# A change to a kernel

A Trainium2 kernel in raw Bass. Each change is traced through the code before it is run; then its result is given, and at the end why.

## The inputs

From the reference program:

~~~python
D_MODEL = 1024
BATCH = 1
SEQ = 256
DEPTH = 2
DEC_BATCH = 1
DEC_SEQ = 256
PAST_LEN = 128
GRID_W = 64
D_FF = 2816
N_EVEN = (DEPTH + 1) // 2
N_ODD = DEPTH // 2
EPS = 1e-6
POOL_WIDTH = D_MODEL // 2
POOL_GROUPS = 4
POOL_GROUP_W = POOL_WIDTH // POOL_GROUPS
POOL_WINDOWS = (2, 4, 8, 16)
HYENA_WIDTH = D_MODEL // 2
HYENA_BANDS = 16
HYENA_EMB = 1 + 2 * HYENA_BANDS
HYENA_FILTER_HIDDEN = 64
HYENA_SHORT = 3
HYENA_MOD_SHIFT = 0.05
HYENA_DECAY_TARGET = 1e-2
HYENA_FAST_DECAY_PCT = 0.3
HYENA_SLOW_DECAY_PCT = 1.5
AB_IN = POOL_WIDTH + 3 * HYENA_WIDTH
AB_OUT = POOL_WIDTH + HYENA_WIDTH
N_HEADS = 16
HEAD_DIM = D_MODEL // N_HEADS
NA_MAX_ROWS = 8
NA_COLS = 16
kernel_name = "hybrid_pool_hyena_natten_encoder"
~~~

The reference program's inputs, by name, type and shape:

~~~text
x_prompt: float32 [1, 256, 1024]
x_sample: float32 [1, 256, 1024]
norm_g: float32 [2, 3, 1024]
ffn_w_gate: float32 [2, 2, 1024, 2816]
ffn_w_up: float32 [2, 2, 1024, 2816]
ffn_w_down: float32 [2, 2, 2816, 1024]
w_in_ab: float32 [1, 1024, 2048]
pool_w: float32 [1, 4, 128, 128]
pool_scale: float32 [1, 512]
short_w: float32 [1, 3, 1536]
short_b: float32 [1, 1536]
filt_w1: float32 [1, 33, 64]
filt_b1: float32 [1, 64]
filt_w2: float32 [1, 64, 64]
filt_b2: float32 [1, 64]
filt_w3: float32 [1, 64, 64]
filt_b3: float32 [1, 64]
filt_freq: float32 [1, 64]
filt_w_out: float32 [1, 64, 1024]
filt_deltas: float32 [1, 1024]
hyena_bias: float32 [1, 512]
w_out_ab: float32 [1, 1024, 1024]
w_qkv: float32 [1, 1024, 3072]
q_norm_g: float32 [1, 64]
k_norm_g: float32 [1, 64]
rpb: float32 [1, 16, 15, 31]
w_o: float32 [1, 1024, 1024]
~~~

## The kernel

This version passes the check below. Parts that the changes do not touch are left out, as marked.

~~~python
from contextlib import ExitStack
import numpy as np
import concourse.bass as bass
from concourse import mybir
F32 = mybir.dt.float32
F32R = mybir.dt.float32r
ACT = mybir.ActivationFunctionType
ALU = mybir.AluOpType
AX = mybir.AxisListType
P = 128
D = 1024
KD = D // P
FF = 2816
KF = FF // P
SEQ = 256
NSEQ = 2
TOK = NSEQ * SEQ
TT = TOK // P
EPS = 1e-6
HEADS = 16
HD = 64
# ... lines 22 to 28 left out
HW = 512
KH = HW // P
# ... lines 31 to 34 left out
MAGIC = 1.5 * 2.0 ** 23
TWO_PI = 2.0 * np.pi
PI_A = 6.28125
PI_B = float(np.float32(np.round((TWO_PI - PI_A) * 2.0 ** 21) / 2.0 ** 21))
PI_C = float(np.float32(TWO_PI - PI_A - PI_B))
SIN_MAX = 3.1415925
# ... lines 41 to 47 stand in the diff
        self.per = slots
        self.gper = len(groups_at)
    def unit(self, i, j):
        return self.unit0 + self.per * i + j
    def group(self, i, j):
        return self.group0 + self.gper * i + self.groups_at.index(j)
def plan():
    up = lambda n: Phase(f"up{n}", KF // 2, 4, KD, [0, 1, 2, 3])
    down = lambda n: Phase(f"down{n}", KD // 2, 4, KF // 2, [1, 3])
# ... lines 57 to 63 stand in the diff
        group += ph.iters * ph.gper
        for s in range(ph.slots):
            uses[s] += ph.iters
        ph.next = phases[n + 1] if n + 1 < len(phases) else None
    return phases
def build_trunk(nc, a, y_prompt, y_sample):
    phases = plan()
    by = {ph.name: ph for ph in phases}
    NEXT_NORM = {"down0": 1, "w_out": 2, "down1": 3, "down2": 4, "w_o": 5}
# ... lines 73 to 85 stand in the diff
            return where.enter_context(nc.sbuf_tensor(name, shape, dt))
        def sem(name):
            return ctx.enter_context(nc.semaphore(name))
        x = sb("x", [P, KD, TOK])
        xh = sb("xh", [P, KD, TOK], F32R)
        xl = sb("xl", [P, KD, TOK], F32R)
        raw = [sb(f"raw{s}", [P, KF // 2, P]) for s in range(4)]
        wh = [sb(f"wh{s}", [P, KF // 2, P], F32R) for s in range(2)]
        wl = [sb(f"wl{s}", [P, KF // 2, P], F32R) for s in range(2)]
        rbc = sb("rbc", [P, TOK])
        sqacc = sb("sqacc", [P, TOK])
        sqtmp = sb("sqtmp", [P, 2, TOK])
        ga = [sb(f"ga{s}", [P, TOK]) for s in range(2)]
# ... lines 99 to 107 stand in the diff
        ident = cst[:, C_ID:C_ID + P]
        def region(rows):
            own = ExitStack()
            got = [sb(*r, where=own) for r in rows]
# ... lines 112 to 118 stand in the diff
        icnt = sb("icnt", [P, 4, SEQ], where=own)
        kf = sb("kf", [P, 2, 2, HW], where=own)
        x0 = sb("x0", [P, KH, TOK], where=own)
        ppad = sb("ppad", [P, 4, NSEQ, PROW], where=own)
        win = [sb(f"win{s}", [P, NSEQ, PROW], where=own) for s in range(2)]
# ... lines 124 to 145 left out
        bank = [ctx.enter_context(nc.psum_tensor(f"bank{b}", [P, TOK], F32)) for b in range(8)]
        raw_in = [sem(f"raw_in{s}") for s in range(4)]
        const_in, vec_in, filt_in, out_in = sem("const_in"), sem("vec_in"), sem("filt_in"), sem("out_in")
        x_in = [sem(f"x_in{s}") for s in range(TT)]
        mix_in, toep_in, braw_in = sem("mix_in"), sem("toep_in"), sem("braw_in")
        high, low, unit_done, evac = sem("high"), sem("low"), sem("unit_done"), sem("evac")
# ... lines 152 to 159 stand in the diff
        pad_done, win_step, pooled = sem("pad_done"), sem("win_step"), sem("pooled")
        kf_mm, kf_done, u_mm, prod_done, spec_done = (sem("kf_mm"), sem("kf_done"), sem("u_mm"), sem("prod_done"),
                                                      sem("spec_done"))
        mix_mm, inv_mm, gated, ah_done, al_done = (sem("mix_mm"), sem("inv_mm"), sem("gated"), sem("ah_done"),
                                                   sem("al_done"))
        s_mm, s_used, mx_done, exp_done, rs_done, p_done = (sem("s_mm"), sem("s_used"), sem("mx_done"), sem("exp_done"),
                                                            sem("rs_done"), sem("p_done"))
        t_mm, t_done, oh_done, ol_done = sem("t_mm"), sem("t_done"), sem("oh_done"), sem("ol_done")
        sqq_done, sqk_done, ms_mm, ms_std, kw_done = (sem("sqq_done"), sem("sqk_done"), sem("ms_mm"), sem("ms_std"),
                                                      sem("kw_done"))
# ... lines 170 to 178 stand in the diff
        def unit_bank(ph, i, j):
            if ph.name == "qkv":
                return (0, 1, 2 if isinstance(i, int) and i == 0 else 0)[j]
# ... lines 182 to 209 stand in the diff
                    with sp.Fori(0, ph.iters) as i:
                        load(ph, i)
        def early(ph, i, j):
            return ph.name == "w_o" and isinstance(i, int) and i == 0 and j == 2
        def split_place(ph, i, j):
# ... lines 215 to 221 left out
        def split_high(act, ph, i, j):
            if ph is None:
                return
            w, r = split_place(ph, i, j)
            act.wait_ge(raw_in[r], 16 * (ph.uses0[r] + 1 + i))
            back = 2 if early(ph, i, j) else 1
            act.wait_ge(unit_done, ph.unit(i, j) - back + UNIT_CREDIT)
            act.activation(wh[w][:, 0:ph.kt, :], raw[r][:, 0:ph.kt, :], ACT.Copy).then_inc(high, 1)
        def split_low(dve, ph, i, j):
            if ph is None:
                return
            w, r = split_place(ph, i, j)
            dve.wait_ge(high, ph.unit(i, j) + 1)
            dve.tensor_tensor(wl[w][:, 0:ph.kt, :], raw[r][:, 0:ph.kt, :], wh[w][:, 0:ph.kt, :].bitcast(F32),
                              ALU.subtract).then_inc(low, 1)
        def chunk_base(norm):
            return KD * norm
# ... lines 239 to 245 stand in the diff
                first = 1
            if ph.iters - 1 > first:
                with eng.Fori(first, ph.iters - 1) as i:
                    body(i, False)
            body(ph.iters - 1, True)
# ... lines 251 to 258 stand in the diff
            act.dma_start(fw3[:, :], a["filt_w3"][0]).then_inc(filt_in, 16)
            def residual(ph, i, j, norm):
                d = out_chunk(ph, i, j)
                act.wait_ge(evac, ph.group(i, j) + 1 + EVAC_CREDIT)
                settle(act)
                residual_parts(norm, d, j // 2 % 2 if ph.name.startswith("down") else j % 2)
            def residual_parts(norm, d, parity):
                act.activation(xh[:, bass.ds(d, 1), :], x[:, bass.ds(d, 1), :], ACT.Copy,
                               scale=col(V_NORM + norm * KD + d)).then_inc(xh_done, 1)
                act.activation(sqtmp[:, parity, :], x[:, bass.ds(d, 1), :], ACT.Square).then_inc(sq_done, 1)
            def norm_std(norm):
                act.wait_ge(mean_mm, norm + 1)
                act.activation(rbc[:, :], bank[7][:, :], ACT.Sqrt, bias=cst[:, C_EPS:C_EPS + 1]).then_inc(std_done, 1)
            def evacuate(ph, i, j):
                if ph.name.startswith("up"):
                    f = 2 * i + j // 2
                    g, u = ga[j // 2], ua[j // 2]
                    if j % 2 == 0:
                        act.wait_ge(evac, ph.group(i, j) + 1 + EVAC_CREDIT)
                        act.activation(g[:, :], g[:, :], ACT.Silu).then_inc(silu_done, 1)
                    else:
                        act.wait_ge(h_done, KF * ffn_of[ph.name] + f + 1)
                        settle(act)
                        act.activation(hh[:, bass.ds(f, 1), :], u[:, :], ACT.Copy).then_inc(hh_done, 1)
                elif ph.name in NEXT_NORM:
                    if j in ph.groups_at:
# ... lines 285 to 299 stand in the diff
                        dst = x0[:, bass.ds(i, 1), :] if j == 2 else ua[j][:, :]
                        act.wait_ge(evac, ph.group(i, j) + 1 + EVAC_CREDIT)
                        settle(act)
                        act.activation(dst, ga[j % 2][:, :], ACT.Identity, bias=col(V_SB + at),
                                       scale=col(V_SW + 3 * KH + at)).then_inc(conv_done, 1)
                    else:
                        act.wait_ge(ut_mm, i + 1)
# ... lines 307 to 321 stand in the diff
                act.dma_start(bias_dram[:, :, r * GRID_W:(r + 1) * GRID_W].rearrange("q h c -> h q c"), src)\
                   .then_inc(toep_in, 16)
            def attention(p, projects, attends, last):
                ph = by["qkv"]
                if projects:
                    if attends:
                        act.wait_ge(mask_done, p)
# ... lines 329 to 337 left out
                    act.wait_ge(evac, ph.group(p, 0) + 1 + EVAC_CREDIT)
                    act.activation(sqq[:, :], qt[:, :], ACT.Square).then_inc(sqq_done, 1)
# ... lines 340 to 345 left out
                def probs_t(h):
                    n = 4 * (p - 1) + h
                    act.wait_ge(t_mm, n + 1)
                    act.wait_ge(pv_mm, n - 1 + VALUE_CREDIT)
                    act.activation(pt[:, h % 2, :, :], bank[2 if h % 2 else 6][:, :].rearrange("p (k q) -> p k q", k=2), ACT.Copy)\
                       .then_inc(t_done, 1)
# ... lines 352 to 354 left out
                if projects:
                    split_high(act, *ahead(ph, p, 1, last))
                    act.wait_ge(evac, ph.group(p, 1) + 1 + EVAC_CREDIT)
                    act.activation(sqk[:, :], kt[:, :], ACT.Square).then_inc(sqk_done, 1)
# ... lines 359 to 408 left out
            for ph in phases:
                if ph.name == "w_in":
                    act.wait_ge(unit_done, ph.unit0 + UNIT_CREDIT)
                    act.dma_start(absd[:, :], a["filt_deltas"].to_broadcast([P, 2 * HW])).then_inc(mix_in, 16)
# ... lines 413 to 418 left out
                if ph.name == "down0":
                    for j in range(4):
                        split_high(act, *ahead(ph, 0, j, False))
                        evacuate(ph, 0, j)
                        if j < 3:
                            act.wait_ge(f_step, 6 * (j + 1))
                            act.activation((fh if j < 2 else h3)[:, :], fa[:, :], ACT.Sin).then_inc(f_sin, 1)
# ... lines 426 to 434 left out
                def decays():
# ... lines 436 to 438 left out
                    for t in range(2):
                        act.activation(decay[:, t, :, :].rearrange("p a c -> p (a c)"), absd[:, :], ACT.Exp,
                                       scale=cst[:, C_T + t:C_T + t + 1]).then_inc(dec_done, 1)
                phase_loop(act, ph, main_body(ph), after_first=decays if ph.name == "w_in" else None)
                if ph.name == "w_in":
                    for n in range(4):
                        act.wait_ge(kf_mm, n + 1)
                        act.activation(kf[:, n // 2, n % 2, :], bank[4 + n][:, :], ACT.Copy).then_inc(kf_done, 1)
                    for g in range(4):
                        act.wait_ge(mix_mm, g + 1)
                        act.activation(ah[:, g, :], bank[g][:, :], ACT.Copy,
                                       scale=col(V_PSCALE + g)).then_inc(ah_done, 1)
# ... lines 451 to 471 stand in the diff
                s = 6 * n
                dve.wait_ge(f_mm, n + 1)
                dve.tensor_scalar(fa[:, :], bank[6][0:HID, 0:SEQ], col(V_B1 + n, HID), col(V_FREQ, HID),
                                  ALU.add, ALU.mult).then_inc(f_step, 1)
                dve.wait_ge(f_step, s + 1)
                dve.tensor_scalar(fk[:, :], fa[:, :], 1.0 / TWO_PI, MAGIC, ALU.mult, ALU.add).then_inc(f_step, 1)
                dve.wait_ge(f_step, s + 2)
                dve.tensor_scalar(fk[:, :], fk[:, :], MAGIC, None, ALU.subtract).then_inc(f_step, 1)
                for m, part in enumerate((PI_A, PI_B, PI_C)):
                    dve.wait_ge(f_step, s + 3 + m)
                    ins = dve.scalar_tensor_tensor(out=fa[:, :], in0=fk[:, :], scalar=-part, in1=fa[:, :],
                                                   op0=ALU.mult, op1=ALU.add)
                    if m < 2:
                        ins.then_inc(f_step, 1)
                    else:
                        ins.then_inc(f_clamp, 1)
                dve.wait_ge(f_clamp, n + 1)
                dve.tensor_scalar(fa[:, :], fa[:, :], SIN_MAX, -SIN_MAX, ALU.min, ALU.max).then_inc(f_step, 1)
            def part_low(norm, d):
                dve.wait_ge(xh_done, chunk_base(norm) + d + 1)
                dve.scalar_tensor_tensor(out=xl[:, bass.ds(d, 1), :], in0=x[:, bass.ds(d, 1), :],
                                         scalar=col(V_NORM + norm * KD + d), in1=xh[:, bass.ds(d, 1), :].bitcast(F32),
# ... lines 494 to 501 stand in the diff
                dve.reciprocal(rbc[:, :], rbc[:, :]).then_inc(rbc_done, 1)
                dve.wait_ge(rbc_done, 2 * norm + 1)
            def sums_cleared(norm):
                dve.memset(sqacc[:, :], 0.0).then_inc(rbc_done, 1)
                dve.wait_ge(rbc_done, 2 * norm + 2)
            def scaled(ph, i, j, out, b, shape=None):
                dve.wait_ge(unit_done, ph.unit(i, j) + 1 + UNIT_CREDIT)
# ... lines 509 to 511 left out
                dve.tensor_tensor(out, src, r, ALU.mult).then_inc(evac, 1)
            def evacuate(ph, i, j):
                if ph.name.startswith("up"):
# ... lines 515 to 517 left out
                    if j % 2:
                        dve.wait_ge(silu_done, n + f + 1)
                        dve.wait_ge(evac, ph.group(i, j) + 1 + EVAC_CREDIT)
# ... lines 521 to 524 left out
                elif ph.name == "w_in":
# ... lines 526 to 539 left out
                    dve.scalar_tensor_tensor(out=dst[:, :, 1:SEQ], in0=src[:, :, 0:SEQ - 1], scalar=col(V_SW + at),
                                             in1=dst[:, :, 1:SEQ], op0=ALU.mult, op1=ALU.add).then_inc(tap_done, 1)
                    dve.wait_ge(tap_done, 2 * n + 1)
                    dve.scalar_tensor_tensor(out=dst[:, :, 0:SEQ - 1], in0=src[:, :, 1:SEQ],
                                             scalar=col(V_SW + 6 * KH + at), in1=dst[:, :, 0:SEQ - 1],
                                             op0=ALU.mult, op1=ALU.add).then_inc(tap_done, 1)
                    if j == 1:
                        dve.wait_ge(tap_done, 2 * n + 2)
                        dve.tensor_tensor(up[:, :], ua[0][:, :], ua[1][:, :], ALU.mult).then_inc(u_done, 1)
                elif j in ph.groups_at:
                    d = out_chunk(ph, i, j)
                    parity = j // 2 % 2 if ph.name.startswith("down") else j % 2
# ... lines 552 to 570 stand in the diff
                    s, a_ = h // 2, h % 2
                    n = 4 * (p - 1) + h
                    dve.wait_ge(s_mm, n + 1)
                    for t in range(2):
                        dve.scalar_tensor_tensor(out=sc[:, h, t, :], in0=bank[4 + h % 2][:, t * SEQ:(t + 1) * SEQ],
                                                 scalar=rqk[:, 0, 2 * s + t, a_:a_ + 1],
                                                 in1=bmask[:, a_, (2 - 2 * t) * GRID_W:(6 - 2 * t) * GRID_W],
                                                 op0=ALU.mult, op1=ALU.add).then_inc(s_used, 1)
                    dve.wait_ge(s_used, 2 * (n + 1) + SCORE_CREDIT)
# ... lines 580 to 598 left out
                if attends:
                    dve.wait_ge(mask_done, p)
# ... lines 601 to 713 left out
        def _(pe):
# ... lines 715 to 731 left out
            def unit(ph, i, j, waits=None, hooks={}, ks=None):
                w = split_place(ph, i, j)[0]
                half = ph.name.startswith("down")
                first = not half or j % 2 == 0
                ends = j in ph.groups_at
                hi, lo = ((hh, hl) if half else (ah, al) if ph.name == "w_out" else (oh, ol) if ph.name == "w_o"
                          else (xh, xl))
                b = unit_bank(ph, i, j)
                ks = ks or range(ph.kt)
                if ks[0] == 0:
                    pe.wait_ge(low, ph.unit(i, j) + 1 + LOW_CREDIT)
                if ks[0] == 0 and first and (ph.name == "qkv" or isinstance(i, int) and i == 0 and j == 0):
                    pe.wait_ge(*bank_read(ph, i, j))
                after = None
                if ph.name != "qkv" and ends:
                    after = bank_read(ph, i + (j + 1) // ph.per, (j + 1) % ph.per)
                for k in ks:
                    if k in hooks:
                        hooks[k]()
                    if waits and waits[k]:
                        pe.wait_ge(*waits[k])
                    last = three(bank[b][:, :], w, k, b, hi, lo, k + (KF // 2 if half and j % 2 else 0),
                                 start=first and k == 0, stop=ends and k == ph.kt - 1,
                                 between=after if k == ph.kt - 1 else None)
                if ks[-1] == ph.kt - 1:
                    last.then_inc(unit_done, 1)
            def norm_mean(norm):
# ... lines 759 to 779 stand in the diff
                pe.matmul(bank[6][0:HID, 0:SEQ], w[:, :], z[:, :], start=True, stop=True).then_inc(f_mm, 1)
            def turn_u(i):
                pe.wait_ge(u_done, i + 1)
                if not isinstance(i, int) or i > 0:
                    pe.wait_ge(ut_done, i)
                    pe.wait_ge(filt_done, 4)
# ... lines 786 to 797 stand in the diff
                    n = 4 * (p - 1) + 2 * s
                    pe.wait_ge(s_used, 2 * n + SCORE_CREDIT)
                    for t in range(2):
                        at = s * SEQ + t * P
                        for a_ in range(2):
                            rows, out = slice(a_ * HD, (a_ + 1) * HD), bank[4 + a_][:, t * SEQ:(t + 1) * SEQ]
# ... lines 804 to 808 left out
                def turn(h):
                    n = 4 * (p - 1) + h
                    pe.wait_ge(p_done, 2 * n + 2)
                    pe.wait_ge(t_done, n - 1 + TURN_CREDIT)
# ... lines 813 to 817 left out
                def values(pair, h):
                    s, a_ = h // 2, h % 2
                    n = 4 * pair + h
                    pe.wait_ge(t_done, n + 1 + TURN_CREDIT)
# ... lines 822 to 825 left out
                    last.then_inc(pv_mm, 1)
# ... lines 827 to 868 left out
                if not projects:
                    ph, ks = by["w_o"], range(KD - 1)
                    parts = [(ol_done, k + 1 + OUT_CREDIT) for k in range(KD)]
                    unit(ph, 0, 0, waits=parts, ks=ks, hooks={1: leftovers, 2: first_scores, 6: lambda: scores(1)})
                    pe.wait_ge(evac, ph.group0 - 1 + EVAC_CREDIT)
                    unit(ph, 0, 1, ks=ks, hooks={0: lambda: (turn(0), turn(1)), 3: first_values,
                                                 4: lambda: (turn(2), turn(3)), 5: lambda: second_values(p - 1)})
                    for j in range(2):
                        unit(ph, 0, j, waits=parts, ks=[KD - 1])
                    return
                if not attends:
                    unit(ph, 0, 0, waits=[(xl_done, chunk_base(4) + k + 1) for k in range(KD)])
# ... lines 881 to 892 left out
            for ph in phases:
                name = ph.name
                if name == "qkv":
                    attention(0, True, False, False)
                    attention(1, True, True, False)
                    with pe.Fori(2, PAIRS) as p:
                        attention(p, True, True, False)
                    continue
# ... lines 901 to 913 stand in the diff
                        rest = range(2, ph.per)
                    elif name.startswith("down"):
                        done = KF * ffn_of[name]
                        unit(ph, 0, 0, waits=[(hl_done, done + KF - 2)] + [None] * (KF // 2 - 1))
                        unit(ph, 0, 1, waits=[None] * (KF // 2 - 2) + [(hl_done, done + KF - 1), (hl_done, done + KF)],
                             hooks=hooks_at(0, 1))
                        rest = range(2, ph.per)
                    else:
                        if name == "w_o":
                            attention(PAIRS, False, True, False)
                            rest = range(2, ph.per)
                        else:
                            unit(ph, 0, 0, waits=[(al_done, k + 1) for k in range(KD)])
                            rest = range(1, ph.per)
                    for j in rest:
                        unit(ph, 0, j, hooks=hooks_at(0, j))
                    if name == "w_in":
                        turn_u(0)
                        pe.wait_ge(mix_in, 16 * 7)
                        for n in range(4):
                            t, half = n // 2, n % 2
# ... lines 935 to 938 left out
                def body(i, last, ph=ph, name=name):
                    for j in range(ph.per):
                        unit(ph, i, j, hooks=hooks_at(i, j))
                    if name == "w_in":
                        turn_u(i)
# ... lines 944 to 951 stand in the diff
                        cs, m = n // 2, n % 2
                        if n == 3:
                            pe.wait_ge(ut_done, KH)
                        for t in range(2):
                            last = pe.matmul(bank[4 + n][:, :], dft[:, cs, t, m * P:(m + 1) * P],
# ... lines 957 to 969 left out
                    pe.wait_ge(evac, ph.group0 + 4 * KH + EVAC_CREDIT)
                    for g in range(4):
                        pe.wait_ge(pooled, g + 1)
                        pe.matmul(bank[g][:, :].rearrange("p (s t) -> p s t", s=NSEQ), poolw[:, g, :],
                                  ppad[:, g, :, PAD:PAD + SEQ], start=True, stop=True).then_inc(mix_mm, 1)
                    pe.wait_ge(prod_done, 16)
                    for c in range(KH):
                        for s in range(NSEQ):
                            if c == 0:
                                pe.wait_ge(spec_done, 4 * (s + 1))
                            for k in range(4):
                                last = pe.matmul(bank[4 + c][:, s * SEQ:(s + 1) * SEQ],
                                                 spec[:, s, k // 2, k % 2, c * P:(c + 1) * P], idft[:, k, :],
                                                 start=(k == 0), stop=(k == 3))
# ... lines 984 to 995 stand in the diff
            pool.wait_ge(mix_in, 16 * 7)
            step = 0
            for g, w in enumerate(WINDOWS):
                if g:
                    pool.wait_ge(pooled, g)
                pool.wait_ge(evac, ph.group(g, 3) + 1 + EVAC_CREDIT)
                src, lo, hi = ppad[:, g, :, :], 0, PROW
                for n in range(g + 1):
# ... lines 1004 to 1006 left out
                    pool.tensor_tensor(dst[:, :, lo:hi], src[:, :, lo - back:hi - back], src[:, :, lo + ahead_:hi + ahead_],
                                       ALU.add).then_inc(win_step, 1)
# ... lines 1009 to 1026 left out
            def mask(p, attends):
# ... lines 1028 to 1030 left out
                pool.tensor_tensor(bmask[:, :, :].rearrange("p h (r c) -> p (h r) c", c=GRID_W),
                                   braw[:, :, :].rearrange("p h (r c) -> p (h r) c", c=GRID_W),
                                   cst[:, C_MASK:C_MASK + GRID_W].unsqueeze(1).to_broadcast([P, 12, GRID_W]), ALU.add)\
                    .then_inc(mask_done, 1)
            def low_parts(p):
# ... lines 1036 to 1038 left out
                pool.tensor_tensor(kl[:, :], kt[:, :], kh[:, :].bitcast(F32), ALU.subtract).then_inc(kl_done, 1)
# ... lines 1040 to 1044 left out
def constants():
# ... lines 1046 to 1068 left out
    return {"c_small": small, "c_dft": dft, "c_z": np.ascontiguousarray(z.T.astype(np.float32))}
_INS = ["x_prompt", "x_sample", "norm_g", "ffn_w_gate", "ffn_w_up", "ffn_w_down", "w_in_ab", "pool_w", "pool_scale",
        "short_w", "short_b", "filt_w1", "filt_b1", "filt_w2", "filt_b2", "filt_w3", "filt_b3", "filt_freq",
        "filt_w_out", "filt_deltas", "hyena_bias", "w_out_ab", "w_qkv", "q_norm_g", "k_norm_g", "rpb", "w_o"]
def parameter_rows(g):
# ... lines 1074 to 1090 stand in the diff
~~~

## The check

Each version is built for the chip and then run in the instruction-level simulator with its race detector on. The run must end, and the outputs must be finite and agree with the reference within bounds. A version can fail by a data race, a semaphore race, a deadlock, NaN or inf, wrong values, a read of memory that it has not written, or a refusal by the build. The simulator fills memory that was never written with NaN and refuses most reads of bytes that still belong to an earlier tile.

## Change 1, to the kernel above

~~~diff
--- before.py
+++ after.py
@@ -41,7 +41,7 @@
 C_ID, C_HEAD, C_EPS, C_T, C_MASK, C_ALL = 0, 128, 130, 131, 133, 197
 V_NORM, V_PSCALE, V_SW, V_SB, V_GQ, V_GK, V_B1, V_FREQ, V_ALL = 0, 48, 52, 88, 100, 101, 102, 105, 106
 UNIT_CREDIT, EVAC_CREDIT, LOW_CREDIT = 2, 2, 3
-SCORE_CREDIT, TURN_CREDIT, VALUE_CREDIT, OUT_CREDIT, COPY_CREDIT, STORE_CREDIT = 4, 2, 2, 1, 1, 16
+SCORE_CREDIT, TURN_CREDIT, VALUE_CREDIT, OUT_CREDIT = 4, 2, 2, 1
 class Phase:
     def __init__(self, name, iters, slots, ktiles, groups_at):
         self.name, self.iters, self.slots, self.kt, self.groups_at = name, iters, slots, ktiles, groups_at
@@ -57,7 +57,7 @@
     phases = [up(0), down(0), Phase("w_in", KH, 4, KD, [0, 1, 2, 3]), Phase("w_out", 2, 4, KD, [0, 1, 2, 3]),
               up(1), down(1), up(2), down(2), Phase("qkv", PAIRS, 3, KD, [0, 1, 2]),
               Phase("w_o", 2, 4, KD, [0, 1, 2, 3]), up(3), down(3)]
-    unit, group, uses = 0, KD, [0] * 4
+    unit, group, uses = 0, 0, [0] * 4
     for n, ph in enumerate(phases):
         ph.unit0, ph.group0, ph.uses0 = unit, group, list(uses)
         unit += ph.iters * ph.per
@@ -73,13 +73,8 @@
     NEXT_NORM["down1"] = 3
     NORM_OF = {"up0": 0, "w_in": 1, "up1": 2, "up2": 3, "qkv": 4, "up3": 5}
     ffn_of = {"up0": 0, "down0": 0, "up1": 1, "down1": 1, "up2": 2, "down2": 2, "up3": 3, "down3": 3}
-    wg = a["ffn_w_gate"].rearrange("l j (k p) f -> (l j) p k f", p=P)
-    wu = a["ffn_w_up"].rearrange("l j (k p) f -> (l j) p k f", p=P)
-    wd = a["ffn_w_down"].rearrange("l j (k p) d -> (l j) p k d", p=P)
-    w_in = a["w_in_ab"].rearrange("o (k p) f -> (o p) k f", p=P)
-    w_out = a["w_out_ab"].rearrange("o (k p) f -> (o p) k f", p=P)
-    w_qkv = a["w_qkv"].rearrange("o (k p) f -> (o p) k f", p=P)
-    w_o = a["w_o"].rearrange("o (k p) f -> (o p) k f", p=P)
+    wg, wu, wd = a["ffn_w_gate"], a["ffn_w_up"], a["ffn_w_down"]
+    w_in, w_out, w_qkv, w_o = a["w_in_ab"], a["w_out_ab"], a["w_qkv"], a["w_o"]
     bias_dram = nc.dram_tensor("bias_by_column", [GRID_W, HEADS, DR * GRID_W], F32).ap()
     with ExitStack() as ctx:
         def sb(name, shape, dt=F32, where=ctx):
@@ -99,9 +94,9 @@
         ua = [sb(f"ua{s}", [P, TOK]) for s in range(2)]
         mean_of = sb("mean_of", [P, P])
         cst = sb("cst", [P, C_ALL])
-        vrow = sb("vrow", [V_ALL, P])
         vec = sb("vec", [P, V_ALL])
         gqk = sb("gqk", [P, 1])
+        seed = sb("seed", [P, 8])
         zT, fw1, fw2, fw3 = sb("zT", [EMB, SEQ]), sb("fw1", [EMB, HID]), sb("fw2", [HID, HID]), sb("fw3", [HID, HID])
         h3 = sb("h3", [HID, SEQ])
         fa, fk, fh = ga[0][0:HID, 0:SEQ], ga[1][0:HID, 0:SEQ], ua[0][0:HID, 0:SEQ]
@@ -112,7 +107,6 @@
             own.close()
             return got
         hh, hl = region([("hh", [P, KF, TOK], F32R), ("hl", [P, KF, TOK], F32R)])
-        (xrow,) = region([("xrow", [P, TT, D])])
         own = ExitStack()
         dft = sb("dft", [P, 2, 2, NFREQ], where=own)
         idft = sb("idft", [P, 4, SEQ], where=own)
@@ -152,8 +146,8 @@
         xh_done, xl_done, sq_done, acc_done = sem("xh_done"), sem("xl_done"), sem("sq_done"), sem("acc_done")
         mean_mm, std_done, rbc_done, mean_of_done = sem("mean_mm"), sem("std_done"), sem("rbc_done"), sem("mean_of_done")
         silu_done, h_done, hh_done, hl_done = sem("silu_done"), sem("h_done"), sem("hh_done"), sem("hl_done")
-        vec_mm, vec_done, f_mm, f_step, f_sin = sem("vec_mm"), sem("vec_done"), sem("f_mm"), sem("f_step"), sem("f_sin")
-        f_clamp, x_mm, pv_mm = sem("f_clamp"), sem("x_mm"), sem("pv_mm")
+        f_mm, f_step, f_sin = sem("f_mm"), sem("f_step"), sem("f_sin")
+        f_clamp, pv_mm = sem("f_clamp"), sem("pv_mm")
         dec_done, filt_mm, filt_done = sem("dec_done"), sem("filt_mm"), sem("filt_done")
         conv_done, tap_done, u_done, ut_mm, ut_done = (sem("conv_done"), sem("tap_done"), sem("u_done"), sem("ut_mm"),
                                                        sem("ut_done"))
@@ -170,9 +164,7 @@
         rqk_done = sem("rqk_done")
         kb_mm, kn_done, v_mm, vs_done = sem("kb_mm"), sem("kn_done"), sem("v_mm"), sem("vs_done")
         qh_done, ql_done, kh_done, kl_done = sem("qh_done"), sem("ql_done"), sem("kh_done"), sem("kl_done")
-        mask_done, gqk_done, y_ready, y_mm, y_copied = (sem("mask_done"), sem("gqk_done"), sem("y_ready"), sem("y_mm"),
-                                                        sem("y_copied"))
-        y_out = [sem(f"y_out{s}") for s in range(2)]
+        mask_done, gqk_done, y_out = sem("mask_done"), sem("gqk_done"), sem("y_out")
         block = ctx.enter_context(nc.Block())
         def settle(eng):
             eng.wait_ge(low, LOW_CREDIT)
@@ -182,28 +174,38 @@
             return j // 2 if ph.name.startswith("down") else j
         def unit_source(ph, i, j):
             if ph.name.startswith("up"):
-                return (wu if j % 2 else wg)[ffn_of[ph.name], :, :, bass.ds((2 * i + j // 2) * P, P)]
+                return (wu if j % 2 else wg)[ffn_of[ph.name], bass.ds(2 * i + j // 2, 1)]
             if ph.name.startswith("down"):
-                return wd[ffn_of[ph.name], :, (j % 2) * (KF // 2):(j % 2 + 1) * (KF // 2),
-                          bass.ds((2 * i + j // 2) * P, P)]
+                half = KF // 2 * P
+                return wd[ffn_of[ph.name], bass.ds(2 * i + j // 2, 1), :, j % 2 * half:(j % 2 + 1) * half]
             if ph.name == "w_in":
-                return w_in[:, :, bass.ds((3 - j) * HW + i * P, P)]
+                return w_in[bass.ds((3 - j) * KH + i, 1)]
             if ph.name == "qkv":
-                return w_qkv[:, :, bass.ds(j * D + i * P, P)]
-            return (w_out if ph.name == "w_out" else w_o)[:, :, bass.ds((4 * i + j) * P, P)]
+                return w_qkv[bass.ds(j * KD + i, 1)]
+            return (w_out if ph.name == "w_out" else w_o)[bass.ds(4 * i + j, 1)]
         @block.sync
         def _(sp):
-            for n in range(4):
-                half = slice(n // 2 * (D // 2), (n // 2 + 1) * (D // 2))
-                sp.dma_start(xrow[:, n % 2 * 2:n % 2 * 2 + 2, half],
-                             (a["x_sample"] if n % 2 else a["x_prompt"])[0].rearrange("(t p) c -> p t c", p=P)[:, :, half])\
-                  .then_inc(x_in[n], 16)
+            def bring_x(n):
+                sp.dma_start(x[:, 2 * n:2 * n + 2, :].rearrange("p k t -> p (k t)"),
+                             a["x_tokens"][:, 2 * n * TOK:2 * (n + 1) * TOK]).then_inc(x_in[n], 16)
+            def bring_weights(ph, i, j):
+                sp.dma_start(raw[j][:, 0:ph.kt, :].rearrange("p k c -> p (k c)"),
+                             unit_source(ph, i, j).rearrange("o p c -> (o p) c")).then_inc(raw_in[j], 16)
+            bring_x(0)
+            bring_weights(phases[0], 0, 0)
+            for n in range(1, 4):
+                bring_x(n)
+            for j in range(1, 4):
+                bring_weights(phases[0], 0, j)
             def load(ph, i):
                 for j in range(ph.per):
                     sp.wait_ge(low, ph.unit(i, j) - 2 + LOW_CREDIT)
-                    sp.dma_start(raw[j][:, 0:ph.kt, :], unit_source(ph, i, j)).then_inc(raw_in[j], 16)
+                    bring_weights(ph, i, j)
             for ph in phases:
-                if ph.name == "w_in":
+                if ph.name == "up0":
+                    with sp.Fori(1, ph.iters) as i:
+                        load(ph, i)
+                elif ph.name == "w_in":
                     for i in range(ph.iters):
                         load(ph, i)
                 else:
@@ -239,7 +241,9 @@
         def out_chunk(ph, i, j):
             return 2 * i + j // 2 if ph.name.startswith("down") else 4 * i + j
         def phase_loop(eng, ph, body, after_first=None, first=0):
-            if after_first or ph.name in NORM_OF or ph.name == "w_o":
+            if ph.name == "up0":
+                first = 1
+            elif after_first or ph.name in NORM_OF or ph.name == "w_o":
                 body(0, False)
                 if after_first:
                     after_first()
@@ -251,8 +255,8 @@
         @block.scalar
         def _(act):
             col = lambda n: vec[:, bass.ds(n, 1)]
+            act.dma_start(vec[:, :], a["v_params"]).then_inc(vec_in, 16)
             act.dma_start(cst[:, :], a["c_small"]).then_inc(const_in, 16)
-            act.dma_start(vrow[:, :], a["v_params"]).then_inc(vec_in, 16)
             act.dma_start(zT[:, :], a["c_z"]).then_inc(filt_in, 16)
             act.dma_start(fw1[:, :], a["filt_w1"][0]).then_inc(filt_in, 16)
             act.dma_start(fw2[:, :], a["filt_w2"][0]).then_inc(filt_in, 16)
@@ -285,15 +289,11 @@
                         residual(ph, i, j, NEXT_NORM[ph.name])
                 elif ph.name == "down3":
                     if j in ph.groups_at:
-                        s, d = j // 2, out_chunk(ph, i, j)
-                        act.wait_ge(y_mm, d + 1)
-                        act.wait_ge(y_out[s], 32 * i + STORE_CREDIT)
-                        act.activation(ua[s][:, :], bank[2 + s][:, :], ACT.Copy).then_inc(y_copied, 1)
-                        act.wait_ge(y_copied, d + 1 + COPY_CREDIT)
+                        d = out_chunk(ph, i, j)
+                        act.wait_ge(evac, ph.group(i, j) + 1 + EVAC_CREDIT)
                         for n, y in enumerate((y_prompt, y_sample)):
-                            act.dma_start(y[0].rearrange("(t p) c -> p t c", p=P)[:, :, bass.ds(d * P, P)],
-                                          ua[s][:, n * SEQ:(n + 1) * SEQ].rearrange("p (t c) -> p t c", t=2))\
-                               .then_inc(y_out[s], 16)
+                            act.dma_start(y[:, bass.ds(d, 1), :], x[:, bass.ds(d, 1), n * SEQ:(n + 1) * SEQ])\
+                               .then_inc(y_out, 16)
                 elif ph.name == "w_in":
                     if j < 3:
                         at = (2 - j) * KH + i
@@ -307,15 +307,28 @@
                         settle(act)
                         act.activation(ut[:, :, bass.ds(i * P, P)], bank[7][:, :].rearrange("p (t c) -> p t c", t=TT),
                                        ACT.Copy).then_inc(ut_done, 1)
+            act.wait_ge(vec_in, 16)
             for d in range(KD):
-                act.wait_ge(evac, d + 1 + EVAC_CREDIT)
+                act.wait_ge(x_in[d // 2], 16)
+                act.activation(xh[:, d, :], x[:, d, :], ACT.Copy, scale=col(V_NORM + d)).then_inc(xh_done, 1)
+                if d == 1:
+                    split_high(act, phases[0], 0, 0)
+            split_high(act, phases[0], 0, 1)
+            for d in range(KD):
+                if d == 4:
+                    split_high(act, phases[0], 0, 2)
                 if d >= 2:
                     act.wait_ge(acc_done, d - 1)
-                residual_parts(0, d, d % 2)
-                if d == 1:
-                    split_high(act, phases[0], 0, 0)
-                if d == 4:
-                    split_high(act, phases[0], 0, 1)
+                act.activation(sqtmp[:, d % 2, :], x[:, d, :], ACT.Square).then_inc(sq_done, 1)
+            split_high(act, phases[0], 0, 3)
+            act.wait_ge(const_in, 16)
+            norm_std(0)
+            split_high(act, phases[0], 1, 0)
+            evacuate(phases[0], 0, 0)
+            evacuate(phases[0], 0, 1)
+            split_high(act, phases[0], 1, 1)
+            evacuate(phases[0], 0, 2)
+            evacuate(phases[0], 0, 3)
             for r in range(DR):
                 src = bass.AP(a["rpb"].tensor, (RPB_R // 2 - ROWS + 1 + r) * RPB_C + RPB_C // 2,
                               [[RPB_R * RPB_C, HEADS], [-1, GRID_W], [1, GRID_W]])
@@ -451,21 +464,17 @@
                     for c in range(KH):
                         act.wait_ge(gated, c + 1)
                         act.activation(ah[:, 4 + c, :], x0[:, c, :], ACT.Copy).then_inc(ah_done, 1)
-            for s in range(2):
-                act.wait_ge(y_out[s], 16 * KD + STORE_CREDIT)
+            act.wait_ge(y_out, 32 * KD)
         @block.vector
         def _(dve):
             col = lambda n, rows=P: vec[0:rows, bass.ds(n, 1)]
             dve.memset(sqacc[:, :], 0.0).then_inc(low, LOW_CREDIT)
             dve.memset(mean_of[:, :], 1.0 / D).then_inc(mean_of_done, 1)
             for n, (s, credit) in enumerate(((unit_done, UNIT_CREDIT), (evac, EVAC_CREDIT), (s_used, SCORE_CREDIT),
-                                             (t_done, TURN_CREDIT), (pv_mm, VALUE_CREDIT), (ol_done, OUT_CREDIT),
-                                             (y_copied, COPY_CREDIT), (y_out[0], STORE_CREDIT), (y_out[1], STORE_CREDIT))):
-                dve.memset(sqtmp[:, 0, n:n + 1], 0.0).then_inc(s, credit)
+                                             (t_done, TURN_CREDIT), (pv_mm, VALUE_CREDIT), (ol_done, OUT_CREDIT))):
+                dve.memset(seed[:, n:n + 1], 0.0).then_inc(s, credit)
             dve.wait_ge(low, LOW_CREDIT)
-            dve.wait_ge(vec_mm, 1)
-            dve.tensor_copy(vec[:, :], bank[7][:, 0:V_ALL]).then_inc(vec_done, 1)
-            dve.wait_ge(vec_done, 1)
+            dve.wait_ge(vec_in, 16)
             dve.scalar_tensor_tensor(out=gqk[:, :], in0=vec[:, V_GQ:V_GQ + 1], scalar=HD ** -0.5,
                                      in1=vec[:, V_GK:V_GK + 1], op0=ALU.mult, op1=ALU.mult).then_inc(gqk_done, 1)
             def filter_layer(n):
@@ -494,8 +503,11 @@
                                          op0=ALU.mult, op1=ALU.subtract).then_inc(xl_done, 1)
             def residual_low(norm, d, parity):
                 part_low(norm, d)
+                add_squares(norm, d, parity)
+            def add_squares(norm, d, parity):
                 dve.wait_ge(sq_done, chunk_base(norm) + d + 1)
-                dve.wait_ge(acc_done, chunk_base(norm) + d)
+                if not isinstance(d, int) or norm or d:
+                    dve.wait_ge(acc_done, chunk_base(norm) + d)
                 dve.tensor_tensor(sqacc[:, :], sqacc[:, :], sqtmp[:, parity, :], ALU.add).then_inc(acc_done, 1)
             def norm_factor(norm):
                 dve.wait_ge(std_done, norm + 1)
@@ -552,19 +564,29 @@
                     factor = 0.5 if ph.name.startswith("down") else 1.0
                     b = unit_bank(ph, i, j)
                     dve.wait_ge(unit_done, ph.unit(i, j) + 1 + UNIT_CREDIT)
-                    out = ga[parity][:, :] if ph.name == "down3" else x[:, bass.ds(d, 1), :]
+                    out = x[:, bass.ds(d, 1), :]
                     dve.scalar_tensor_tensor(out=out, in0=bank[b][:, :], scalar=factor, in1=x[:, bass.ds(d, 1), :],
                                              op0=ALU.mult, op1=ALU.add).then_inc(evac, 1)
                     if ph.name != "down3":
                         residual_low(NEXT_NORM[ph.name], d, parity)
             for d in range(KD):
-                dve.wait_ge(x_mm, d + 1)
-                dve.tensor_copy(x[:, d, :], bank[d][:, :]).then_inc(evac, 1)
-            split_low(dve, phases[0], 0, 0)
+                part_low(0, d)
+                if d == 1:
+                    split_low(dve, phases[0], 0, 0)
+            split_low(dve, phases[0], 0, 1)
             for d in range(KD):
-                part_low(0, d)
                 if d == 4:
-                    split_low(dve, phases[0], 0, 1)
+                    split_low(dve, phases[0], 0, 2)
+                add_squares(0, d, d % 2)
+            split_low(dve, phases[0], 0, 3)
+            norm_factor(0)
+            evacuate(phases[0], 0, 0)
+            split_low(dve, phases[0], 1, 0)
+            evacuate(phases[0], 0, 1)
+            sums_cleared(0)
+            evacuate(phases[0], 0, 2)
+            split_low(dve, phases[0], 1, 1)
+            evacuate(phases[0], 0, 3)
             def attention(p, projects, attends, last):
                 ph = by["qkv"]
                 def maxima(h):
@@ -759,21 +781,10 @@
                 pe.wait_ge(mean_of_done, 1)
                 pe.wait_ge(acc_done, chunk_base(norm) + KD)
                 pe.matmul(bank[7][:, :], mean_of[:, :], sqacc[:, :], start=True, stop=True).then_inc(mean_mm, 1)
-            pe.wait_ge(const_in, 16)
-            pe.wait_ge(vec_in, 16)
-            pe.transpose(bank[7][:, 0:V_ALL], vrow[:, :], cst[0:V_ALL, C_ID:C_ID + V_ALL]).then_inc(vec_mm, 1)
-            for d in range(KD):
-                if d % 4 == 0:
-                    pe.wait_ge(x_in[d // 4 * 2], 16)
-                    pe.wait_ge(x_in[d // 4 * 2 + 1], 16)
-                if d == 7:
-                    pe.wait_ge(vec_done, 1)
-                for t in range(TT):
-                    last = pe.transpose(bank[d][:, t * P:(t + 1) * P], xrow[:, t, d * P:(d + 1) * P], ident)
-                last.then_inc(x_mm, 1)
             def filter_layer(n):
                 if n == 0:
                     pe.wait_ge(filt_in, 64)
+                    pe.wait_ge(const_in, 16)
                 else:
                     pe.wait_ge(f_sin, n)
                 w, z = ((fw1, zT), (fw2, fh), (fw3, fh))[n]
@@ -786,12 +797,6 @@
                 for t in range(TT):
                     last = pe.transpose(bank[7][:, t * P:(t + 1) * P], up[:, t * P:(t + 1) * P], ident)
                 last.then_inc(ut_mm, 1)
-            def turn_y(d, s):
-                pe.wait_ge(evac, by["down3"].group0 + d + 1 + EVAC_CREDIT)
-                pe.wait_ge(y_copied, d - 1 + COPY_CREDIT)
-                for t in range(TT):
-                    last = pe.transpose(bank[2 + s][:, t * P:(t + 1) * P], ga[s][:, t * P:(t + 1) * P], ident)
-                last.then_inc(y_mm, 1)
             def attention(p, projects, attends, last_one):
                 ph = by["qkv"]
                 def scores(s):
@@ -901,13 +906,14 @@
                 def hooks_at(i, j, name=name):
                     if name == "down0" and isinstance(i, int) and j > 0:
                         return {2: lambda: filter_layer(j - 1)}
-                    if name == "down3" and j == 2:
-                        return {8: lambda: turn_y(2 * i, 0)}
-                    if name == "down3" and j == 0 and not (isinstance(i, int) and i == 0):
-                        return {8: lambda: turn_y(2 * i - 1, 1)}
                     return {}
                 def first(ph=ph, name=name):
-                    if name in NORM_OF:
+                    if name == "up0":
+                        unit(ph, 0, 0, waits=[(xl_done, k + 1) for k in range(KD)])
+                        unit(ph, 0, 1)
+                        unit(ph, 0, 2, hooks={6: lambda: norm_mean(0)})
+                        rest = range(3, ph.per)
+                    elif name in NORM_OF:
                         norm = NORM_OF[name]
                         unit(ph, 0, 0, waits=[(xl_done, chunk_base(norm) + k + 1) for k in range(KD)])
                         unit(ph, 0, 1, hooks={1: lambda: norm_mean(norm)})
@@ -944,8 +950,6 @@
                 first()
                 with pe.Fori(1, ph.iters) as i:
                     body(i, False)
-                if name == "down3":
-                    turn_y(KD - 1, 1)
                 if name == "w_in":
                     pe.wait_ge(filt_done, 8)
                     for n in range(4):
@@ -984,12 +988,6 @@
                         last.then_inc(inv_mm, 1)
         @block.gpsimd
         def _(pool):
-            pool.wait_ge(low, LOW_CREDIT)
-            for d in range(KD):
-                pool.wait_ge(sq_done, d + 1)
-                if d:
-                    pool.wait_ge(acc_done, d)
-                pool.tensor_tensor(sqacc[:, :], sqacc[:, :], sqtmp[:, d % 2, :], ALU.add).then_inc(acc_done, 1)
             ph = by["w_in"]
             pool.wait_ge(unit_done, ph.unit0 + UNIT_CREDIT)
             pool.memset(ppad[:, :, :, :], 0.0).then_inc(pad_done, 1)
@@ -1074,17 +1072,29 @@
     rows = [g["norm_g"].reshape(-1, P), g["pool_scale"].reshape(-1, P), g["short_w"].reshape(-1, P),
             g["short_b"].reshape(-1, P)]
     rows += [np.tile(g[name], (1, 2)) for name in ("q_norm_g", "k_norm_g", "filt_b1", "filt_b2", "filt_b3", "filt_freq")]
-    return np.concatenate(rows)
+    return np.ascontiguousarray(np.concatenate(rows).T)
+def tiles(w):
+    n, k, m = w.size // (w.shape[-2] * w.shape[-1]), w.shape[-2] // P, w.shape[-1] // P
+    return np.ascontiguousarray(w.reshape(n, k, P, m, P).transpose(0, 3, 2, 1, 4)).reshape(n, m, P, k * P)
+def features_first(x):
+    return x.reshape(-1, KD, P).transpose(2, 1, 0)
 def kernel(**inputs):
     import concourse.bacc as bacc
     from concourse.bass_utils import run_bass_kernel_spmd
     nc = bacc.Bacc("TRN2", target_bir_lowering=False, num_devices=1)
     given = {name: np.ascontiguousarray(inputs[name]) for name in _INS}
     given.update(constants(), v_params=parameter_rows(given))
+    given["x_tokens"] = np.ascontiguousarray(
+        np.concatenate([features_first(given.pop("x_prompt")), features_first(given.pop("x_sample"))], axis=2)
+    ).reshape(P, KD * TOK)
+    for name in ("ffn_w_gate", "ffn_w_up", "ffn_w_down"):
+        given[name] = tiles(given[name])
+    for name in ("w_in_ab", "w_out_ab", "w_qkv", "w_o"):
+        given[name] = tiles(given[name])[0]
     arrays = {f"in_{name}": v for name, v in given.items()}
     args = {name: nc.dram_tensor(f"in_{name}", v.shape, mybir.dt.from_np(v.dtype), kind="ExternalInput").ap()
             for name, v in given.items()}
-    outs = [nc.dram_tensor(name, (1, SEQ, D), F32, kind="ExternalOutput").ap() for name in ("y_prompt", "y_sample")]
+    outs = [nc.dram_tensor(name, (P, KD, SEQ), F32, kind="ExternalOutput").ap() for name in ("y_prompt", "y_sample")]
     build_trunk(nc, args, *outs)
     got = run_bass_kernel_spmd(nc, [arrays], core_ids=[0]).results[0]
-    return got["y_prompt"], got["y_sample"]
+    return tuple(np.ascontiguousarray(got[name].transpose(2, 1, 0)).reshape(1, SEQ, D) for name in ("y_prompt", "y_sample"))
~~~

### Trace

1. The hunks in order.
 - Constants: COPY_CREDIT and STORE_CREDIT go.
 - `plan`: `group` starts at 0 instead of KD.
 - Weight views become pre-tiled DRAM arrays.
 - SBUF: `vrow` and `xrow` leave; `seed` [P,8] arrives.
 - Semaphores: `vec_mm`, `vec_done`, `x_mm`, `y_ready`, `y_mm`, `y_copied` go; `y_out` becomes one.
 - Sync: `x` is loaded directly, `raw[0..3]` are preloaded, and up0 loads start at trip 1.
 - `phase_loop`: up0 starts at 1.
 - ACT: `vec` loaded directly, stores taken from `x`, an explicit up0 first trip.
 - DVE: `vec_in` wait, squares summed here, the same explicit first trip.
 - PE: input transposes and `turn_y` go; `norm_mean(0)` moves to unit 2.
 - Pool: its square sums go.
 - Host: retiling and transposes.

2. Host layouts. `tiles` turns (n, k, P, m, P) into n, m, P, k·P. For up, `wg[ffn, ds(2i+j//2, 1)]` is [1,128,1024], and `raw[j][:, 0:8, :]` flattens to [128,1024] as k then c. For down, `half` = 11·128 = 1408, so j odd takes columns 1408:2816, which are k tiles 11..21; the destination is 11·128 = 1408. For w_in the old column (3-j)·512 + 128i is tile (3-j)·4 + i, as written. For qkv j·1024 + 128i is tile 8j + i; for w_out, tile 4i + j. All match in shape and index.

3. Activations. `features_first` gives [p, k, t]; the concatenation on axis 2 gives 512 tokens, prompt first. `bring_x(n)` takes columns 1024n..1024(n+1), chunks 2n and 2n+1. The output [p, k, t] is transposed (2,1,0) to t, k, p, which is feature k·128+p. `parameter_rows` now yields [128,106], what `vec` held after the old transpose.

4. Who orders the first reads of `x` and `vec`? ACT has `act.wait_ge(vec_in, 16)` and `act.wait_ge(x_in[d // 2], 16)` before each `xh`. DVE waits `vec_in` itself, and `part_low` waits `xh_done` d+1, which follows ACT's wait on `x_in`. Each `x_in[n]` carries one DMA, so 16 means landed, as the Trainium skill's DMA page requires of the full count. `cst` is waited by ACT before `norm_std(0)`, and by PE inside `filter_layer(0)` in down0, ahead of `turn_u`. Pool's mask comes after its wait on w_in's `unit_done`, later than both.

5. Sum of squares. `sqacc` is cleared with an increment of `low` by 3, and DVE waits `low` 3. Add 0 skips the `acc_done` wait, but the memset is already waited for; add d waits `acc_done` d. Square d writes `sqtmp[d%2]` after `acc_done` d-1, that is, after add d-2: d=2 needs 1, d=7 needs 6. The seeds now write `seed`, away from `sqtmp`. Pool no longer touches `sqacc`, so `acc_done` has DVE as its only incrementer.

6. Does the first trip cycle? ACT `split_high` 0,0 needs `unit_done` 1 and 0,1 needs 2; the credit is 2. DVE does eight `part_low`, with splits 0 and 1 taking `low` to 4 and 5. PE unit 0 needs `low` 4 and `xl_done` 1..8. ACT at d=4 needs `unit_done` 3, unit 0; squares 0..3 were issued, so DVE has adds 0..3 before its own `high` 3 wait. `low` becomes 6, which unit 2 wants. Squares 4..7 and adds 4..7 follow, so `acc_done` reaches 8. `split_high` 0,3 needs `unit_done` 4, unit 1, independent of the norm.

7. At k=6 of unit 2 PE issues `norm_mean(0)` on bank 7, away from bank 2. ACT's `norm_std(0)` waits `mean_mm` 1, then split 1,0 waits `unit_done` 5, unit 2 complete. DVE passes `norm_factor(0)` and evacuates 0,0 (`evac` 3), which ACT's Silu waits for with group0 = 0: 0+1+2. DVE's split 1,0 wants `high` 5, supplied before that Silu. `evacuate` 0,1 needs Silu; ACT's copy for 0,1 needs `h_done`; neither waits on the next split. Split 1,1 needs `unit_done` 6, unit 3, whose `low` 7 came from split 0,3. The order closes among the printed waits.

8. Could PE block on `bank_read` between units 0 and 3? Its body is left out. A wait for group 0's evacuation ahead of unit 2 would block `norm_mean`, because the factor comes from that unit. up uses banks j, so units 0..3 have four fresh banks and bank 0 is first reused by unit 4. Whether the unseen formula for first-trip banks stays at or under the credit of 2 is not printed; with group0 lowered by 8, its values also fall by 8 along with the `evac` increments removed. No printed line shows a failure.

9. Raw reuse. Trip 1 of load waits `low` ≥ 4-2+3 = 5 for slot 0, so units 0 and 1 are split; slot 3 waits 8, units 0..4. Trip 10, slot 0 (unit 40), waits 41, units 0..37, while its previous owner is unit 36. `raw_in[0]` reaches 32 only after the second DMA, and that DMA is issued after the first wait was met. The preloaded slots match `16 * (0 + 1 + 0)`.

10. Loop handover. The explicit part performs splits 0..5 and evacuations 0..3, so trip 1 begins at `first = 1` with two units ahead, as trip 0 began before with units 0 and 1. The range is trips 1..9, then `body(10, True)`; PE runs 1..10 in its `Fori`. `sums_cleared(0)` follows `norm_factor(0)`, so `rbc_done` reaches 2. The memset of `sqacc` comes after `std_done`, hence after PE's read.

11. Stores. ACT waits `evac` for chunk d, then two DMAs read `x` chunk d; nothing writes `x` after that chunk's evacuation. `y_out` gets 8·2·16 = 256 and the only wait is 32·8 = 256, so no partial count is trusted. The shapes are [128,1,256] on both sides. Space shrinks: `seed` adds 32 bytes per partition while `vrow`'s 512 leave; `xrow` was an overlay.

12. Forecast: a pass. The riskiest new access is `mean_of` × `sqacc` in unit 2, closed by `pe.wait_ge(acc_done, chunk_base(norm) + KD)`. The remaining doubt is the unseen `bank_read`, where a strict formula would mean a hang.

Verdict before the run: it passes the check (chance of passing: 82 in 100).

### Result

The version passed the check. It also gave the right result on a Trainium2 chip.

## Why change 1 passed

A near version failed with a data race:

~~~text
RaceCondition: Single-core race (core 0)
WRITE(sqtmp) without proper synchronization with prior op WRITE(sqtmp) which is DVE instruction #4, but this WRITE is only synchronized with DVE instructions through #3.
Prior Instruction I-2092 : DVE Memset out=[dt.float32@sqtmp_set+1:[[1024, 128], [1, 1]]] mode=Const constant=0  update:S[evac]+=2
Current Instruction I-606 : ACT Activation out=[dt.float32@sqtmp_set:[[1024, 128], [1, 512]]] in=[dt.float32@x_set:[[4096, 128], [1, 512]], 0, 1, 0] func=ActivationFunctionType.Square  update:S[sq_done]++1
~~~

From that version to this one:

~~~diff
--- before.py
+++ after.py
@@ -97,4 +97,5 @@
         vec = sb("vec", [P, V_ALL])
         gqk = sb("gqk", [P, 1])
+        seed = sb("seed", [P, 8])
         zT, fw1, fw2, fw3 = sb("zT", [EMB, SEQ]), sb("fw1", [EMB, HID]), sb("fw2", [HID, HID]), sb("fw3", [HID, HID])
         h3 = sb("h3", [HID, SEQ])
@@ -472,5 +473,5 @@
             for n, (s, credit) in enumerate(((unit_done, UNIT_CREDIT), (evac, EVAC_CREDIT), (s_used, SCORE_CREDIT),
                                              (t_done, TURN_CREDIT), (pv_mm, VALUE_CREDIT), (ol_done, OUT_CREDIT))):
-                dve.memset(sqtmp[:, 0, n:n + 1], 0.0).then_inc(s, credit)
+                dve.memset(seed[:, n:n + 1], 0.0).then_inc(s, credit)
             dve.wait_ge(low, LOW_CREDIT)
             dve.wait_ge(vec_in, 16)
~~~

The easiest place to break was the scratch that DVE clears to hand out its starting credits. Here it is `dve.memset(seed[:, n:n + 1], 0.0).then_inc(s, credit)`, into `seed = sb("seed", [P, 8])`, which nothing printed reads or otherwise writes.

The near version cleared `sqtmp[:, 0, n:n + 1]` instead. Its message pairs I-2092, the memset of `sqtmp` column 1 that adds 2 to `evac` (DVE instruction #4), with I-606, ACT's Square into `sqtmp` parity 0. ACT was synchronized only through DVE #3. That fits the count: #1 clears `sqacc`, #2 `mean_of`, #3 raises `unit_done` by 2. ACT's waits before the first Square are `vec_in`, `x_in`, `raw_in` and `unit_done` 1 and 2, and #3 alone satisfies the last two.

Before change 1 the same memsets into `sqtmp` were safe: `act.wait_ge(evac, d + 1 + EVAC_CREDIT)` needed a DVE copy that came after all of them. The direct load of `x` removed that wait. The rule, from the message, is that a wait covers DVE only up to the instruction whose increment it needs.

The trace in hindsight. The forecast was right. Step 5 decided it with "The seeds now write `seed`, away from `sqtmp`", though it did not say that ACT's first Square has only `unit_done` between itself and the seeds; step 12 put the main risk elsewhere, on `mean_of` × `sqacc`.

Recounted: splits 0,0 to 0,3 need `unit_done` 1 to 4, 1,0 needs 5, 1,1 needs 6; `low` 4 to 7 serves units 0 to 3; `y_out` ends at 256.

Step 8 rested on left-out lines: `bank_read` is not printed. The branch behind "up uses banks j", on which step 7's "away from bank 2" also leans, is printed: `return j // 2 if ph.name.startswith("down") else j`, an unchanged line of the diff. The run ended with right values in the simulator and on a chip, which settles the doubt about a hang there.

To carry over. When a change removes a wait ahead of an engine's first write to a scratch buffer, list every earlier compute write to those bytes, credit-seeding memsets included, and check that a remaining wait needs the increment of that write or of a later compute instruction on its engine.
